# A change to a kernel

A Trainium2 kernel in raw Bass. Each change is traced through the code before it is run; then its result is given, and at the end why.

## The inputs

From the reference program:

~~~python
D_MODEL = 1024
BATCH = 1
SEQ = 512
DEPTH = 1
POOL_WINDOWS = (2, 4, 8, 16)
POOL_GROUPS = len(POOL_WINDOWS)
POOL_GROUP_DIM = D_MODEL // 16
POOL_WIDTH = POOL_GROUPS * POOL_GROUP_DIM
ATTN_PATTERNS = ((128, 1), (512, 4), (2048, 16))
N_ATTN_GROUPS = len(ATTN_PATTERNS)
HEAD_DIM = 64
HEADS_PER_GROUP = 4
N_ATTN_HEADS = N_ATTN_GROUPS * HEADS_PER_GROUP
ATTN_WIDTH = N_ATTN_HEADS * HEAD_DIM
ATTN_OUT_WIDTH = HEADS_PER_GROUP * HEAD_DIM
ROPE_THETA = 10000.0
BLOCK = 128
N_BRANCHES = 2
IN_WIDTH = POOL_WIDTH + 3 * ATTN_WIDTH + N_BRANCHES * D_MODEL
D_FF = ((8 * D_MODEL // 3 + 255) // 256) * 256
N_MOD = 9
EPS = 1e-6
DEPTH_2 = 2
N_MIXERS = 2
N_CONV_LAYERS = (DEPTH_2 + N_MIXERS - 1) // N_MIXERS
N_ATTN_LAYERS = DEPTH_2 // N_MIXERS
CONV_WIDTH = 3
N_HEADS = 16
KV_LATENT = 128
N_IDX_HEADS = 8
IDX_DIM = 64
TOPK_MAX = 256
Q_BLOCK = 128
ATTN_IN_WIDTH = N_HEADS * KV_LATENT + KV_LATENT + N_IDX_HEADS * IDX_DIM + IDX_DIM + N_IDX_HEADS
N_BUCKETS = 32
def setup_inputs(seed=0):
    out = dict(first_inputs(seed))
    for name, value in second_inputs(seed + 1).items():
        if name != "x":
            out[name + "_2"] = value
    return out
def setup_inputs(seed=0):
    import zlib
    import numpy as np
    out = dict(_drawn_inputs(seed))
    spreads = {}
    factors = {'g_norm_ffn1': 4.297,
     'g_norm_mix': 4.205,
     'pool_scale': 2.729,
     'g_norm_ffn2': 4.483,
     'kv_norm_g_2': 8.0,
     'kidx_ln_g_2': 8.0,
     'kidx_ln_b_2': 8.0,
     'router_bg_2': 6.78,
     'router_be_2': 8.0}
    for name, (base, spread) in spreads.items():
        noise = np.random.default_rng([zlib.crc32(name.encode()), seed]).standard_normal(out[name].shape)
        drawn = base * np.exp(spread * noise) if base else spread * noise
        out[name] = __import__('jax').numpy.asarray(drawn.astype(out[name].dtype))
    for name, factor in factors.items():
        out[name] = (out[name] * factor).astype(out[name].dtype)
    return out
~~~

## The kernel

This version passes the check below. Parts that the changes do not touch are left out, as marked.

~~~python
from contextlib import ExitStack
import numpy as np
import concourse.bass as bass
from concourse import mybir
F32 = mybir.dt.float32
I32 = mybir.dt.int32
U32 = mybir.dt.uint32
F32R = mybir.dt.float32r
ALU = mybir.AluOpType
ACT = mybir.ActivationFunctionType
AXX = mybir.AxisListType.X
P = 128
SEQ = 512
D = 1024
KT = D // P
TT = SEQ // P
# ... lines 17 to 41 left out
QUADS = EXPERTS // QUAD
# ... lines 43 to 46 left out
ADA_FIRST = 8
ADA_FFN = 32
ADA_ALL = 36
ADA_STEPS = KT + 1
MIX = 22
PC = {}
# ... lines 53 to 55 left out
    PC[_name] = _at
    _at += _n
N_PARAM = _at
CC = {}
# ... lines 60 to 65 left out
N_KEEP = CC["rot"]
def constants():
# ... lines 68 to 90 left out
    for tile in range(2):
        for half in range(2):
            w = 2 ** (1 + 2 * tile + half)
            at = CC["recip"] + tile * SEQ
# ... lines 95 to 103 left out
class Steps:
    def __init__(self, eng, sem):
        self.eng, self.sem, self.n = eng, sem, 0
    def did(self, ins):
        self.n += 1
        ins.then_inc(self.sem, 1)
    def wait(self):
        self.eng.wait_ge(self.sem, self.n)
def build(nc, A, out):
    with ExitStack() as ctx:
# ... lines 114 to 116 left out
        def sem(name):
            if name not in _sems:
                _sems[name] = ctx.enter_context(nc.semaphore(name))
            return _sems[name]
        H = sb("H", [P, KT, SEQ])
        HT = H[:].rearrange("p k s -> p (k s)").rearrange("p (t d) -> p t d", t=TT)
        with nc.sbuf_tensor("U", [P, KT, SEQ], F32) as U:
# ... lines 124 to 127 left out
        keep = sb("keep", [P, N_KEEP])
        par = sb("par", [P, N_PARAM])
        mod = sb("mod", [P, 72])
        gains = sb("gains", [P, 24])
        gates = sb("gates", [P, 24])
        csil = sb("csil", [P, KT])
# ... lines 134 to 138 left out
        ones = sb("ones", [P, P])
# ... lines 140 to 148 left out
        with nc.sbuf_tensor("arena", [P, 28544], F32) as arena, nc.sbuf_tensor("ring", [P, RING, CHUNK], F32) as ring:
# ... lines 150 to 152 left out
        bank = [ctx.enter_context(nc.psum_tensor(f"bank{i}", [P, 512], F32)) for i in range(8)]
        ident = keep[:, CC["ident"]:CC["ident"] + P]
        causal = keep[:, CC["causal"]:CC["causal"] + P]
        before = keep[:, CC["before"]:CC["before"] + P]
        counting = keep[:, CC["count"]:CC["count"] + 2 * MAX_TURNS]
        lane = keep[:, CC["lane"]:CC["lane"] + P]
        invf = keep[:, CC["invf"]:CC["invf"] + 1]
        def area(at, *shape):
            n = int(np.prod(shape))
            assert at + n <= 28544, (at, shape)
            v = arena[:, at:at + n]
            if len(shape) == 2:
                v = v.rearrange("p (a b) -> p a b", a=shape[0])
            if len(shape) == 3:
                v = v.rearrange("p (a b c) -> p a b c", a=shape[0], b=shape[1])
            return v
        def rounded(at, a, b):
            assert at + a * b <= 28544
            return parts[:, at:at + a * b].rearrange("p (a b) -> p a b", a=a)
        def col(name, i=0):
            return par[:, PC[name] + i:PC[name] + i + 1]
        spread = nc.dram_tensor("bias_spread", [P, HEADS2, 640], F32, kind="Internal").ap()
        scratch = nc.dram_tensor("bias_rows", [HEADS2, 640], F32, kind="Internal").ap()
        lnrows = nc.dram_tensor("ln_rows", [8, D], F32, kind="Internal").ap()
# ... lines 177 to 182 stand in the diff
        UM = (ring_low[:, 4:6].rearrange("p r c -> p (r c)").rearrange("p (k s) -> p k s", k=KT),
              SEL[:].rearrange("p t d -> p (t d)").rearrange("p (k s) -> p k s", k=KT))
        UQ = (ring_low[:, 0:2].rearrange("p r c -> p (r c)").rearrange("p (k s) -> p k s", k=KT), UM[1])
        WHM = rounded(14432, 3, CHUNK)
        WHG = rounded(20576, 1, CHUNK)
# ... lines 188 to 213 left out
        LROW = area(28160, P)
# ... lines 215 to 268 left out
        ROW2 = area(27440, D)
# ... lines 270 to 279 left out
            return (bank[2 * t % 4], bank[2 * t % 4 + 1]) if j == 1 else (bank[t], bank[4 + t])
        def ln_col(j, which, k):
            return col(("ln1_", "ln2_")[j % 2] + which, 8 * (j // 2) + k)
        def tall(w, c0, n):
            return w[:, c0:c0 + n].rearrange("(k p) n -> p k n", p=P)
        def flat(w, k0, nk, c0, n):
# ... lines 286 to 292 stand in the diff
        first = {}
        def outs(stream, name, w, kts):
            first[name] = len(stream)
            n = 0
            for half in range(2):
                for k0 in range(0, kts, 4):
                    n += 1
# ... lines 300 to 314 stand in the diff
            for c in range(FT // 2):
# ... lines 316 to 322 stand in the diff
        mix_at, ada_mix = {}, {}
        for c, n in [(7, 4)] + [(c, 6 + 2 * c) for c in range(7)] + [(8, MIX), (9, MIX)]\
                + [(10 + g, MIX + 2 + 2 * g) for g in range(8)]:
            mix_at[c] = len(stream_a)
            stream_a.append((tall(A["w_in"], 256 * c, 256), KT, 256, "mix_tile", n))
            if 2 <= c < 2 + ADA_ALL - ADA_FFN:
                ada_mix[ADA_FFN + c - 2] = len(stream_a)
                ada_chunks(1)
        first["branch"] = len(stream_a)
        stream_a.append((flat(A["w_pool_branch"], 0, 2, 0, 1024), 2, 1024, "merge_ab", 8))
        stream_a.append((flat(A["w_attn_branch"], 0, 2, 0, 1024), 2, 1024, "merge_ab", 8))
        outs(stream_a, "mix_out", A["w_out"], KT)
        ffn_stream(1)
        first["conv"] = len(stream_a)
        for j in range(4):
            for which, at in enumerate((1024, 2048, 0)):
                stream_a.append((tall(A["conv_w_in"], at + 256 * j, 256), KT, 256,
                                 ("conv_c", "conv_h", "conv_b")[which], 2 * j + 2))
        outs(stream_a, "conv_out", A["conv_w_out"], KT)
        first["dsa"] = 0
        for n, c in enumerate((8, 9, 10)):
            stream_b.append((tall(A["attn_w_in"], 256 * c, 256 if c < 10 else 200), KT, 256 if c < 10 else 200,
                             ("qi_mm", "qi_mm", "kv_mm")[n], (1, 3, 2)[n]))
        for c in range(8):
            stream_b.append((tall(A["attn_w_in"], 256 * c, 256), KT, 256, "dsa_q", 2 * c + 2))
# ... lines 348 to 353 stand in the diff
                return (n - first["mix"]) % 4
            if n < first["branch"]:
                return 2 + (n - mix_at[10]) % 2
            if n < first["ffn1"]:
                return (2, 0, 3, 1, 4, 5)[n - first["branch"]]
            return (n - first["ffn1"]) % RING
        def slot_b(n):
            if n < 3:
                return n
            return 4 - n % 2 if n < first["dsa_out"] else (n - first["dsa_out"]) % RING
        slots = {"a": [slot_a(n) for n in range(len(stream_a))], "b": [slot_b(n) for n in range(len(stream_b))]}
        held, loads = [None] * RING, [0] * RING
        freed, count, last_use = {"a": [], "b": []}, {"a": [], "b": []}, {}
        for which in "ab":
            for n, slot in enumerate(slots[which]):
                if which == "a" and n == first["branch"]:
                    held[0], held[1], held[4], held[5] = [("mix_tile", MIX + v) for v in (14, 16, 16, 16)]
                if which == "b" and n == first["dsa_out"]:
                    held[0], held[1], held[2], held[5] = [("dsa_q", v) for v in (16, 16, 16, 14)]
                freed[which].append(held[slot])
                held[slot] = streams[which][n][3:]
                loads[slot] += 1
                count[which].append(loads[slot])
            last_use[which] = list(held)
        splits, split_at = [], {}
        for name, which, ns in [
                ("ffn0", "a", [ffn_at(0, c) + w for c in range(FT // 2) for w in range(2)]),
                ("ffn0_out", "a", range(first["ffn0_out"], first["ffn0_out"] + 12)),
                ("mix", "a", [mix_at[c] for c in (0, 1, 2, 3, 4, 5, 6, 8, 9)]),
                ("gates", "a", [mix_at[10 + g] for g in range(8)]),
                ("mix_out", "a", range(first["mix_out"], first["mix_out"] + 4)),
# ... lines 385 to 392 left out
        tiles_at, n_ = {}, 0
# ... lines 394 to 436 left out
        def chunk(which, n):
            _, nk, cols, _, _ = streams[which][n]
            return wview(slots[which][n], nk, cols)
        def landed(eng, which, n, more=0):
            eng.wait_ge(sem(f"w_{slots[which][n]}"), 16 * count[which][n] + more)
# ... lines 442 to 450 left out
        def _(sp):
# ... lines 452 to 461 left out
            for n in range(len(stream_a)):
                if n == 2:
                    sp.dma_start(xtok, A["x"].rearrange("a (t p) d -> p (a t) d", p=P)).then_inc(sem("x_in"), 16)
# ... lines 465 to 468 left out
            for layer in range(2):
                used = last_use["ab"[layer]]
# ... lines 471 to 478 left out
                sp.wait_ge(sem("t_low"), tiles_at[name] + (2 * HEADS2 if layer else KT))
# ... lines 480 to 508 left out
        def _(pool):
# ... lines 510 to 514 left out
            pool.dma_start(posi, A["positions"][0].partition_broadcast(P)).then_inc(sem("rows"), 16)
            pool.wait_ge(sem("ffn_a"), 2)
            for l in range(2):
# ... lines 518 to 521 left out
                pool.dma_start(rbias[:, l, 0:GROUPS], A["router_bg"][l].partition_broadcast(P)).then_inc(sem("rows"), 16)
                pool.dma_start(rbias[:, l, GROUPS:72], A["router_be"][l].partition_broadcast(P)).then_inc(sem("rows"), 16)
            pool.dma_start(kvg[:], A["kv_norm_g"][0].partition_broadcast(P)).then_inc(sem("rows"), 16)
            pool.dma_start(lng[:], A["kidx_ln_g"][0].partition_broadcast(P)).then_inc(sem("rows"), 16)
            pool.dma_start(lnb[:], A["kidx_ln_b"][0].partition_broadcast(P)).then_inc(sem("rows"), 16)
            pool.wait_ge(sem("side_out"), 1)
            pool.dma_start(lnrows.rearrange("v (k p) -> (v k) p", p=P), LROW[0:64]).then_inc(sem("ln_vectors"), 16)
# ... lines 529 to 532 left out
            for name, dst in (("rot", rotm), ("mod4", mod4)):
                pool.dma_start(dst, A["consts"][:, CC[name]:CC[name] + P]).then_inc(mixc, 16)
# ... lines 535 to 539 left out
            st.wait()
            for g in range(4):
                r = 64 * (g % 2)
                pool.dma_start(wpool[r:r + 64, g // 2, r:r + 64], A["w_pool"][g]).then_inc(sem("wpool"), 16)
# ... lines 544 to 548 left out
            st.wait()
            N = slice(16, 528)
            st.did(pool.tensor_tensor(PS2[:, :, N], PB[:, :, N], PB[:, :, 15:527], ALU.add))
            st.wait()
            st.did(pool.tensor_tensor(PS4[:, :, N], PS2[:, :, N], PS2[:, :, 14:526], ALU.add))
            st.wait()
            st.did(pool.tensor_tensor(PD[0:64, 0], PS2[0:64, 0, N], PRC[0:64, 0], ALU.mult))
            st.wait()
            st.did(pool.tensor_tensor(PD[64:P, 0], PS4[64:P, 0, N], PRC[64:P, 0], ALU.mult))
            st.wait()
            st.did(pool.tensor_tensor(PS2[:, 1, N], PS4[:, 1, N], PS4[:, 1, 12:524], ALU.add))
            st.wait()
            st.did(pool.tensor_tensor(PD[0:64, 1], PS2[0:64, 1, N], PRC[0:64, 1], ALU.mult))
            st.wait()
            st.did(pool.tensor_tensor(PS4[64:P, 1, N], PS2[64:P, 1, N], PS2[64:P, 1, 8:520], ALU.add))
            st.wait()
            st.did(pool.tensor_tensor(PD[64:P, 1], PS4[64:P, 1, N], PRC[64:P, 1], ALU.mult))
            st.wait()
            pool.tensor_tensor(PD, PD, PB[:, :, N], ALU.subtract).then_inc(sem("pool_d"), 1)
            for layer in range(2):
# ... lines 569 to 576 left out
                for t in range(TT):
                    if t == 0:
                        st.wait()
                    pool.tensor_tensor(HT[:, t], HT[:, t], ROWS[:, 1], ALU.add).then_inc(sem("resid"), 1)
                if layer == 0:
# ... lines 582 to 585 left out
                    pool.dma_start(RB[0:BUCKETS], A["rel_bias"]).then_inc(sem("bias_dma"), 16)
# ... lines 587 to 597 left out
                    st.wait()
# ... lines 599 to 603 left out
        def _(act):
            st = Steps(act, sem("act_step"))
            A_ = nc.scalar.activation
            act.dma_start(par[:], A["params"]).then_inc(sem("par"), 16)
            act.dma_start(keep[:], A["consts"][:, 0:N_KEEP]).then_inc(sem("keep"), 16)
            def evac(dst, src, s):
                A_(dst, src, ACT.Copy).then_inc(sem(s), 1)
            act.wait_ge(sem("par"), 16)
            A_(csil[:], par[:, PC["c"]:PC["c"] + KT], ACT.Silu).then_inc(sem("csil"), 1)
            act.wait_ge(sem("x_in"), 16)
# ... lines 614 to 616 left out
            for k in range(KT):
                act.wait_ge(sem("x_tp"), k + 1)
                evac(H[:, k], bank[k % 4][:], "x_h")
            def weights_high(i, j=None, more=0):
                which, n = splits[i]
                landed(act, which, n, more)
                if i >= WBUF and high_free(i):
                    s, v = high_free(i)
                    act.wait_ge(sem(s), v if j is None else j)
                buf, nk, cols = high(i)
                A_(buf, ring[:, slots[which][n], 0:nk * cols], ACT.Copy).then_inc(sem("w_high"), 1)
            def tile_high(dst, src):
                A_(dst, src, ACT.Copy).then_inc(sem("t_high"), 1)
            def out_high(name, kts, rhs, dst, ready, norm_no=None):
                n = 2 * -(-kts // 4)
                for q in range(n):
# ... lines 633 to 646 left out
                    if q == n // 2 + 1 and norm_no is not None:
                        squares(norm_no, range(4))
            def squares(i, tiles):
                for k in tiles:
                    act.wait_ge(sem("h"), 8 * (i - 1) + k + 1)
                    A_(U[:, k], H[:, k], ACT.Square).then_inc(sem("squares"), 1)
            def norm(i, shift, split=False):
                if i == 0:
                    act.wait_ge(sem("pool_step"), 4)
                    st.wait()
                A_(small[:, 56:57], epsc[:, 0:1], ACT.Sqrt)
                if i:
                    squares(i, range(4, KT))
                    act.wait_ge(sem("sumsq"), i)
                A_(small[:, 48:52], bank[0][:, 0:4] if i else small[:, 60:64], ACT.Sqrt, scale=1.0 / D,
                   bias=epsc[:, 0:1]).then_inc(sem("root"), 1)
                if i == 0:
                    weights_high(0)
# ... lines 665 to 670 stand in the diff
                        A_(UP[0][:, k], U[:, k], ACT.Identity, bias=shift(k)).then_inc(sem("t_high"), 1)
                        continue
                    A_(U[:, k], U[:, k], ACT.Identity, bias=shift(k)).then_inc(sem("u"), 1)
                    if k:
                        act.wait_ge(sem("u"), k)
                        tile_high(UM[0][:, k - 1], U[:, k - 1])
                if i == 1:
                    act.wait_ge(sem("u"), KT)
                    tile_high(UM[0][:, KT - 1], U[:, KT - 1])
            def ffn(i):
                a, silu, base, s0 = sem("ffn_a"), sem("ffn_silu"), FT * i, split_at[f"ffn{i}"]
                def tile(j, r):
                    act.wait_ge(a, j + (base + 1))
                    dst = G[:, j] if isinstance(j, int) else G[:, bass.ds(j, 1)].rearrange("p a s -> p (a s)")
# ... lines 685 to 689 left out
                with act.Fori(0, 3) as it:
                    for r in range(3):
                        more = it * (16 if i else 32)
                        weights_high(s0 + 4 + 2 * r, it * 6 + (base + 2 * r + 2), more)
                        for s in range(2):
                            tile(it * 6 + (2 + 2 * r + s), s)
                        weights_high(s0 + 5 + 2 * r, it * 6 + (base + 2 * r + 4), more)
# ... lines 697 to 730 left out
            def moe(l):
                A_(BEFORE, before, ACT.Copy).then_inc(sem("moe_ge"), 1)
                A_(ONES, ones[:], ACT.Copy).then_inc(sem("moe_ge"), 1)
# ... lines 734 to 757 left out
                def turned(i):
                    for p in range(2):
                        act.wait_ge(sem("turn_tp"), i * 2 + (p + 1))
                        evac(HM[:, p], bank[p][:, 256:384], "turn_ht")
# ... lines 762 to 778 left out
                rows_low(i0)
                one_turn(i0, True)
                act.wait_ge(sem("moe_plan"), l + 1)
                n = last_turn(act, l)
                with act.Fori(i0 + 1, n) as i:
                    one_turn(i, True)
# ... lines 785 to 791 stand in the diff
            A_(sinT, TB[:, 0], ACT.Sin).then_inc(sem("tables"), 1)
            A_(cosT, TB[:, 1], ACT.Sin).then_inc(sem("tables"), 1)
            weights_high(split_at["mix"] + 1)
            weights_high(split_at["mix"] + 2)
            for m in range(MIX):
                act.wait_ge(sem("mix_tile"), m + 1)
                src = bank[m % 4][:]
                if m < 4:
                    evac(V[:, 0, m], src[:, 0:256], "mix_evac")
                elif m < 6:
                    evac(PB[:, m - 4, 16:528], src, "mix_evac")
                elif m < 12:
                    act.wait_ge(sem("tables"), 2)
                    evac(Q[:, m - 6], src, "mix_evac")
                elif m < 18:
                    evac(K[:, m - 12], src, "mix_evac")
                else:
                    evac(V[:, 1:3, m - 18], src.rearrange("p (g n) -> p g n", g=2), "mix_evac")
# ... lines 810 to 861 left out
            def residual(g):
                act.wait_ge(sem("side_tp"), g + 2)
# ... lines 864 to 911 left out
            for i in range(len(units) + 3):
# ... lines 913 to 923 left out
                if i >= 3:
                    u = i - 3
                    n = (units[u][0] + 1) * P
                    if u % 2 == 0:
                        act.wait_ge(sem("att_tp"), ATT["tp"] + u + 1)
# ... lines 929 to 934 left out
            act.wait_ge(sem("att_tp"), ATT["tp"] + 64)
# ... lines 936 to 941 left out
        def _(dve):
            st = Steps(dve, sem("dve_step"))
            TSc, STT, TTn = nc.vector.tensor_scalar, nc.vector.scalar_tensor_tensor, nc.vector.tensor_tensor
            def seq(ins):
                st.did(ins)
                st.wait()
            dve.wait_ge(sem("par"), 16)
            dve.wait_ge(sem("csil"), 1)
            def ada(n, a, r, more=0, buf=AC):
                landed(dve, "a", n, more)
                if not isinstance(a, int) or a >= ADA_FIRST:
                    dve.wait_ge(sem("ada_mm"), a - 1)
                elif a >= 4:
                    dve.wait_ge(sem("ada_mm"), a - 3)
                w = chunk("a", n)
                for k in range(KT):
                    acc = buf[:, r % 2, k % 2]
                    if k < 2:
                        i = TSc(acc, w[:, k], csil[:, k:k + 1], None, ALU.mult)
                    else:
                        if k % 2 == 0:
                            dve.wait_ge(sem("ada_step"), steps_before(a) + k)
                        i = STT(out=acc, in0=w[:, k], scalar=csil[:, k:k + 1], in1=acc, op0=ALU.mult, op1=ALU.add)
                    i.then_inc(sem("ada_step"), 1)
                dve.wait_ge(sem("ada_step"), steps_before(a) + KT)
                TTn(buf[:, r % 2, 0], buf[:, r % 2, 0], buf[:, r % 2, 1], ALU.add).then_inc(sem("ada_step"), 1)
            def ada_mod(a, r, at=4):
                dve.wait_ge(sem("ada_mm"), a + 1)
                if isinstance(a, int):
                    dst, b = mod[:, 2 * a:2 * a + 2], par[:, PC["b_ada"] + 2 * a:PC["b_ada"] + 2 * a + 2]
                else:
                    dst, b = mod[:, bass.ds(a * 2, 2)], par[:, bass.ds(a * 2 + PC["b_ada"], 2)]
                TTn(dst, bank[at + r % 2][:, 0:2 * P:P], b, ALU.add).then_inc(sem("ada_mod"), 1)
# ... lines 975 to 982 left out
            def weights_low(i, j=None):
                dve.wait_ge(sem("w_high"), (i if j is None else j) + 1)
                n = slots[splits[i][0]][splits[i][1]]
                buf, nk, cols = high(i)
                TTn(ring_low[:, n, 0:nk * cols], ring[:, n, 0:nk * cols], buf.bitcast(F32), ALU.subtract)\
                    .then_inc(sem("w_low"), 1)
            def tile_low(m, pair, at, src):
                dve.wait_ge(sem("t_high"), m + 1)
                TTn(pair[1][:, at], src, pair[0][:, at].bitcast(F32), ALU.subtract).then_inc(sem("t_low"), 1)
            def out_low(name, kts, rhs, pair, first_half, presum=None, idle=None, half_at=None):
                n = 2 * -(-kts // 4)
                m = tiles_at[name]
                for q in range(n):
# ... lines 996 to 1007 left out
                    if presum is not None and q == min(n // 2 + 2, n - 1):
                        dve.wait_ge(sem("squares"), 8 * presum - 4)
                        st.did(TTn(U[:, 0], U[:, 0], U[:, 1], ALU.add))
                        st.did(TTn(U[:, 2], U[:, 2], U[:, 3], ALU.add))
                        st.wait()
                        TTn(U[:, 0], U[:, 0], U[:, 2], ALU.add).then_inc(sem("presum"), 1)
            def roots(i):
                dve.wait_ge(sem("root"), i + 1)
                seq(nc.vector.reciprocal(small[:, 52:56], small[:, 48:52]))
# ... lines 1017 to 1024 stand in the diff
                    high_part = UP[0][:, k].bitcast(F32)
                    if shift is None:
                        i = TTn(UP[1][:, k], U[:, k], high_part, ALU.subtract)
                    else:
                        i = STT(out=UP[1][:, k], in0=U[:, k], scalar=shift(k), in1=high_part,
                                op0=ALU.add, op1=ALU.subtract)
                    i.then_inc(sem("t_low"), 1)
                for k in range(KT):
                    STT(out=U[:, k], in0=H[:, k], scalar=gain(k), in1=bank[6][:],
                        op0=ALU.mult, op1=ALU.mult).then_inc(sem("normed"), 1)
                    if parts_of and k:
                        rest(k - 1)
                if parts_of:
                    rest(KT - 1)
            def ffn(i):
                b, g, silu, base, s0 = sem("ffn_b"), sem("ffn_g"), sem("ffn_silu"), FT * i, split_at[f"ffn{i}"]
                def tile(j, r):
                    dve.wait_ge(silu, j + (base + 1))
                    dve.wait_ge(b, j + (base + 1))
                    dst = G[:, j] if isinstance(j, int) else G[:, bass.ds(j, 1)].rearrange("p a s -> p (a s)")
                    TTn(dst, bank[2 * (r % 2) + 1][:], dst, ALU.mult).then_inc(g, 1)
                def some_ada(c, it, which):
# ... lines 1047 to 1053 stand in the diff
                    now = None if it is None else it * 6
                    n = 3 if c in (0, 10) else 2
                    for s in range(2):
                        if i == 0:
                            some_ada(c, it, range(1, n) if s else range(1))
                        if s_next[s] is not None:
                            weights_low(s_next[s], None if it is None else it * 6 + s_next[s])
                        j = 2 * c + s
                        tile(j if it is None else it * 6 + j, s)
                pair(0, None, (s0 + 2, s0 + 3))
                with dve.Fori(0, 3) as it:
                    for r in range(3):
                        pair(1 + r, it, (s0 + 4 + 2 * r, s0 + 5 + 2 * r))
                pair(10, None, (s0 + 22, None))
                if i == 0:
                    ada_mod(ADA_FFN - 1, ADA_FFN - 1)
                    dve.wait_ge(sem("ada_mod"), ADA_FFN)
# ... lines 1071 to 1074 left out
                    st.wait()
                out_low(f"ffn{i}_out", FT, lambda k: G[:, k], UP,
                        lambda: gated_add(f"ffn{i}_out", 6, 16 * i, 0), 1 + 2 * i, None if i else angles)
            def bank_ready(name, n, half, d):
                if half and d < 3:
                    dve.wait_ge(sem("out_bank"), 3 * OUTS.index(name) + d + 1)
                else:
                    dve.wait_ge(sem(name + "_used"), n * (half + 1))
            def gated_add(name, n, gate, half):
# ... lines 1084 to 1088 left out
            def deep_add(j, t, half, src):
                n = 4 * j + (4 + t if half else t) + 1
                h = HT[:, t, 512 * half:512 * half + 512]
                STT(out=h, in0=h, scalar=ALPHA, in1=src, op0=ALU.mult, op1=ALU.add).then_inc(sem("ht"), 1)
                dve.wait_ge(sem("ht"), n)
                st.did(nc.vector.bn_stats(BNS[:, t, 6 * half:6 * half + 6], h))
            def moments(j, t):
                st.wait()
                nc.vector.bn_aggr(MV[:, t], BNS[:, t]).then_inc(sem("mv"), 1)
            def normal(j, t):
                dve.wait_ge(sem("sd"), 4 * j + t + 1)
                seq(nc.vector.reciprocal(RS[:, t:t + 1], SD[:, t:t + 1]))
                TSc(HT[:, t], HT[:, t], MV[:, t, 0:1], RS[:, t:t + 1], ALU.subtract, ALU.mult).then_inc(sem("xn"), 1)
# ... lines 1102 to 1113 left out
            def token_rest(j, t):
                dve.wait_ge(sem("xt"), 2 * j + t + 1)
                TTn(XTL[:, :, P * t:P * t + P], HT[:, t].rearrange("p (k a) -> p k a", k=KT),
                    XTH[:, t].rearrange("p (k a) -> p k a", k=KT).bitcast(F32), ALU.subtract).then_inc(sem("xt_low"), 1)
# ... lines 1118 to 1136 left out
            def angles():
# ... lines 1138 to 1143 left out
                seq(TSc(k1, k1, big, None, ALU.subtract))
                c1 = 6.28125
                c2 = float(np.float32(np.round((2 * np.pi - c1) * 2 ** 22) / 2 ** 22))
                c3 = float(2 * np.pi - c1 - c2)
                for c in (c1, c2, c3):
                    seq(STT(out=ang, in0=k1, scalar=-c, in1=ang, op0=ALU.mult, op1=ALU.add))
                top = 3.1415925
                seq(TSc(k1, ang, float(np.pi / 2), None, ALU.add))
                seq(TSc(turn, k1, float(np.pi), float(-2 * np.pi), ALU.is_gt, ALU.mult))
# ... lines 1153 to 1173 stand in the diff
            weights_low(split_at["mix"])
            for k in range(KT):
                if k < KT - 1:
                    dve.wait_ge(sem("v_mm"), k + 1)
                else:
                    dve.wait_ge(sem("mix_tile"), 4)
                tile_low(tiles_at["mix"] + k, UM, k, U[:, k])
# ... lines 1181 to 1183 left out
            for r in range(12):
# ... lines 1185 to 1188 left out
                if r % 2 == 0 and r // 2 <= ADA_ALL - ADA_FFN:
                    a = ADA_FFN + r // 2
                    if a < ADA_ALL:
                        ada(ada_mix[a], a, a, buf=AC_MIX)
                    if a > ADA_FFN:
                        ada_mod(a - 1, a - 1, 6)
# ... lines 1195 to 1198 left out
                st.wait()
                TTn(t, RT[:, 0], RT[:, 1], ALU.add).then_inc(sem("rope"), 1)
                dve.wait_ge(sem("rope"), r + 1)
            dve.wait_ge(sem("ada_mod"), ADA_ALL)
            modulated_gates(2)
            st.wait()
            dve.wait_ge(sem("pool_d"), 1)
            dve.wait_ge(sem("yp"), 2)
            def masked(p):
# ... lines 1208 to 1221 left out
                for s in range(2):
                    u = 2 * p + s
                    st.wait()
# ... lines 1225 to 1248 left out
            for d in range(KT):
# ... lines 1250 to 1254 left out
                st.wait()
# ... lines 1256 to 1273 left out
            st.wait()
# ... lines 1275 to 1296 left out
            dve.wait_ge(sem("side_out"), 9)
            deep_out("conv_out", 2, 0, 0)
            layer_norm(0, lambda t: deep_out("conv_out", 2, 0, 1, (t,)))
            def moe(l):
# ... lines 1301 to 1328 left out
                st.wait()
# ... lines 1330 to 1344 left out
                TTn(dif, best2, best1, ALU.subtract).then_inc(sem("moe_m"), 1)
# ... lines 1346 to 1359 left out
                def picked(i, now):
                    for j in range(2):
                        TTn(EQ[:, j], lanes4, over_lanes(now[:, 4 * j:4 * j + 4]), ALU.is_equal).then_inc(made, 1)
# ... lines 1363 to 1382 left out
                st.wait()
# ... lines 1384 to 1403 left out
                st.wait()
# ... lines 1405 to 1414 left out
                def next_picks(i):
                    dve.wait_ge(sem("turn_oht"), i)
                    b = BASE[:, i:i + 1] if isinstance(i, int) else BASE[:, bass.ds(i, 1)]
                    TSc(NOW, PICK, b, None, ALU.subtract).then_inc(sem("turn_now"), 1)
# ... lines 1419 to 1424 left out
                def rest(i):
                    for h in range(2):
                        dve.wait_ge(sem("turn_yh"), i * 2 + (h + 1))
                        STT(out=YL[:, h], in0=bank[4 + h][:], scalar=WL, in1=YH[:, h].bitcast(F32),
                            op0=ALU.mult, op1=ALU.subtract).then_inc(sem("turn_yl"), 1)
# ... lines 1430 to 1479 left out
            st.wait()
# ... lines 1481 to 1488 left out
            st.wait()
            for t in range(TT):
                st.did(nc.vector.tensor_reduce(DS[:, 200 + t:201 + t], KI[:, t, 0:64], AXX, ALU.add))
            st.wait()
# ... lines 1493 to 1495 left out
            st.wait()
# ... lines 1497 to 1509 left out
            st.wait()
            for t in range(TT):
                st.did(TTn(KI[:, t, 64:128], KI[:, t, 0:64], lnb[:], ALU.add))
            st.wait()
# ... lines 1514 to 1533 left out
            st.wait()
            for r in range(TOPK // 8):
# ... lines 1536 to 1540 left out
                st.wait()
# ... lines 1542 to 1544 left out
                st.wait()
            TSc(CAUSAL[:, 0], causal, -1.0, None, ALU.mult).then_inc(sem("mask"), 1)
            nc.vector.tensor_copy(IDENT[:, 0], ident).then_inc(sem("mask"), 1)
# ... lines 1548 to 1553 left out
            for i in range(len(units) + 8):
                if i < len(units):
# ... lines 1556 to 1558 left out
                    dve.wait_ge(sem("att_mm"), ATT["mm"] + i + 1)
                    if i >= 4:
                        dve.wait_ge(sem("att_tp"), ATT["tp"] + i - 3)
# ... lines 1562 to 1567 left out
                if i >= 3 and i % 2 == 0 and i - 3 < len(units):
                    u = i - 3
                    n = (units[u][0] + 1) * P
                    dve.wait_ge(sem("att_tp"), ATT["tp"] + u + 1)
# ... lines 1572 to 1575 left out
                for g in given_at(i - 1):
# ... lines 1577 to 1580 left out
                    if g == 14:
                        for k in range(4):
                            tile_low(tiles_at["dsa_out"] + k, UP, out_slot("dsa_out", 0) + k, Q2[:, k])
# ... lines 1584 to 1586 left out
            out_low("dsa_out", HEADS2, lambda k: Q2[:, k], UP, lambda: deep_out("dsa_out", 4, 2, 0), half_at=6)
# ... lines 1588 to 1590 left out
        def _(pe):
            mm, tp = nc.tensor.matmul, nc.tensor.transpose
            pe.wait_ge(sem("pool_step"), 1)
            def ada(a, r, at=4, buf=AC, half=None):
                pe.wait_ge(sem("ada_step"), steps_before(a) + ADA_STEPS)
                if not isinstance(a, int) or a >= 2:
                    pe.wait_ge(sem("ada_mod"), a - 1)
                for j in range(2):
# ... lines 1599 to 1614 stand in the diff
                    x = mm(bank[0][:, t:t + 1], U[:, k, P * t:P * t + P], ones[:, 0:1],
                           start=(first_ and t == 0), stop=(k == KT - 1 and t == TT - 1))
                if k == KT - 1:
                    x.then_inc(sem("sumsq"), 1)
            def rstd(i):
                for t in range(TT):
                    pe.wait_ge(sem("diag"), TT * i + t + 1)
                    x = mm(bank[6][:, P * t:P * t + P], ones[:], diag[:, t], start=True, stop=True)
                x.then_inc(sem("rstd"), 1)
            def norm(i):
                for k in range(5, KT):
# ... lines 1626 to 1646 stand in the diff
                           start=first_ and n == 0, stop=last_ and n == 2)
                return i
            def ffn(i):
                a, b, g, base, s0 = sem("ffn_a"), sem("ffn_b"), sem("ffn_g"), FT * i, split_at[f"ffn{i}"]
                def pair(c, r, it):
                    for s in range(2):
                        if it is not None or r > 0:
                            pe.wait_ge(g, c * 2 + (base + s - 1))
                        if s == 0 and it is None and r == 0:
                            pe.wait_ge(sem("w_low"), s0 + 2)
                        if it is None and r == s == 0:
                            for k in range(KT):
                                pe.wait_ge(sem("t_low"), tiles_at[f"ffn{i}"] + k + 1)
                                for which, sm in enumerate((a, b)):
                                    x = passes(bank[which][:], both(s0 + which), (k, slice(0, P)),
                                               (UP[0][:, k], UP[1][:, k]), k == 0, k == KT - 1)
                                    if k == KT - 1:
                                        x.then_inc(sm, 1)
                        for which, sm in enumerate((a, b)) if it is not None or r + s else ():
# ... lines 1666 to 1668 left out
                            for k in range(KT):
                                x = passes(bank[2 * s + which][:], w, (k, slice(P * s, P * s + P)),
                                           (UP[0][:, k], UP[1][:, k]), k == 0, k == KT - 1)
                            x.then_inc(sm, 1)
                        if i == 0:
                            for a_ in (ada_of(r)[1:] if s else ada_of(r)[:1]):
                                ada(a_ if it is None else it * 6 + a_, a_)
# ... lines 1676 to 1681 left out
                if i == 0:
                    pe.wait_ge(sem("ada_mod"), ADA_FFN)
                outproj(f"ffn{i}_out", FT, UP, 1 + 2 * i)
            def outproj(name, kts, x, norm_no=None):
                i, t = split_at[name], tiles_at[name]
                n = -(-kts // 4)
                def product(half, c, k, d):
                    q = half * n + c
                    at = 4 * (q % 2) + k - 4 * c
                    return passes(bank[4 * half + d][:], both(i + q), (k - 4 * c, slice(P * d, P * d + P)),
                                  (x[0][:, at], x[1][:, at]), k == 0, k == kts - 1)
                for half in range(2):
                    for c in range(n):
                        tiles = range(4 * c, min(4 * c + 4, kts))
                        pe.wait_ge(sem("w_low"), i + half * n + c + 1)
                        if half == 0 or c < n - 1:
                            for k in tiles:
                                pe.wait_ge(sem("t_low"), t + k + (half * kts if kts > KT else 0) + 1)
# ... lines 1700 to 1705 left out
                        pe.wait_ge(sem("t_low"), t + kts + (kts if kts > KT else 0))
# ... lines 1707 to 1715 left out
            def token_output(name, kts, x, turn, logits):
                i, tl, n = split_at[name], tiles_at[name], kts // 4
                def product(half, c, k, t):
                    q = half * n + c
                    at = out_slot(name, q) + k - 4 * c
# ... lines 1721 to 1725 left out
                def ready(half, c):
                    pe.wait_ge(sem("w_low"), i + half * n + c + 1)
                    pe.wait_ge(sem("t_low"), tl + 4 * c + 4 + (kts if half and kts > KT else 0))
# ... lines 1729 to 1769 left out
            def rot(r):
# ... lines 1771 to 1776 left out
                mm(bank[4 + r % 2][:], rotm, src, start=True, stop=True).then_inc(sem("rot"), 1)
# ... lines 1778 to 1787 left out
            for m in range(4, MIX):
                pe.wait_ge(sem("mix_evac"), m - 3)
                if m < 18:
                    c, j = (m - 4) // 2, m % 2
                    pe.wait_ge(sem("w_low"), split_at["mix"] + c + 1)
                    for k in range(KT):
                        if m == 4:
                            pe.wait_ge(sem("t_low"), tiles_at["mix"] + k + 1)
# ... lines 1796 to 1813 left out
            for k in range(2):
                mm(bank[6 + k][:], wpool[:, k], PD[:, k], start=True, stop=True).then_inc(sem("yp_mm"), 1)
            def scores(p):
                hp, c = p // CLASSES, p % CLASSES
                pe.wait_ge(sem("att_s"), 2 * p)
                for g in range(3):
                    for s in range(2):
                        R = slice(64 * s, 64 * s + 64)
# ... lines 1822 to 1885 left out
            def residual(g):
                pe.wait_ge(sem("normed"), 32)
                if g >= 2:
                    pe.wait_ge(sem("side_out"), g)
                for k in range(4):
                    x = tp(bank[6 + g % 2][:, P * k:P * k + P], U[:, 4 * (g % 2) + k, P * (g // 2):P * (g // 2) + P], ident)
                x.then_inc(sem("side_tp"), 1)
            for j in range(4):
                for s in range(2):
# ... lines 1895 to 1898 left out
                    if d == 0:
                        pe.wait_ge(sem("w_low"), split_at["conv"] + 2)
                        for k in range(KT):
                            pe.wait_ge(sem("t_low"), tiles_at["conv"] + k + 1)
# ... lines 1903 to 1917 left out
            pe.wait_ge(sem("side_out"), 9)
            pe.wait_ge(sem("rows"), 16 * 12)
            token_output("conv_out", KT, UP, lambda t: turn_tokens(0, t), lambda t: logits_of(0, t))
            def moe(l):
# ... lines 1922 to 1967 left out
                def turn(i):
                    for p in range(2):
                        pe.wait_ge(sem("turn_h"), i * 2 + (p + 1))
                        tp(bank[p][:, 256:384], HB[:, p], ident).then_inc(sem("turn_tp"), 1)
# ... lines 1972 to 2013 left out
                landed = 16 * (QUADS * l + 1)
# ... lines 2015 to 2019 left out
                landed = 16 * QUADS * (l + 1)
# ... lines 2021 to 2055 left out
            qi(1, chunk("b", 1), 0).then_inc(sem("qi_mm"), 1)
            qi(2, chunk("b", 1), P).then_inc(sem("qi_mm"), 1)
# ... lines 2058 to 2069 left out
            for j in range(2):
                for k in range(KT):
                    pe.wait_ge(sem("t_high"), tiles_at["dsa_q"] + k + 1)
                    for n in range(2):
                        mm(query_bank(j)[:], w[n][:, k, P * j:P * j + P], UQ[0][:, k], start=(k == n == 0), stop=False)
            for j in range(2):
                for k in range(KT):
                    pe.wait_ge(sem("t_low"), tiles_at["dsa_q"] + k + 1)
# ... lines 2078 to 2091 left out
            for qb in range(1, TT):
                for h in range(IDX_HEADS):
# ... lines 2094 to 2097 left out
                    R = slice(64 * (h % 2), 64 * (h % 2) + 64)
# ... lines 2099 to 2159 left out
def kernel(**inputs):
# ... lines 2161 to 2165 left out
    arrays, A = {}, {}
    def give(name, a):
        a = _np.ascontiguousarray(a)
        arrays[f"in_{name}"] = a
        A[name] = nc.dram_tensor(f"in_{name}", a.shape, _mybir.dt.from_np(a.dtype), kind="ExternalInput").ap()
# ... lines 2171 to 2183 left out
~~~

## The check

Each version is built for the chip and then run in the instruction-level simulator with its race detector on. The run must end, and the outputs must be finite and agree with the reference within bounds. A version can fail by a data race, a semaphore race, a deadlock, NaN or inf, wrong values, a read of memory that it has not written, or a refusal by the build. The simulator fills memory that was never written with NaN and refuses most reads of bytes that still belong to an earlier tile.

## Change 1, to the kernel above

~~~diff
--- before.py
+++ after.py
@@ -177,6 +177,8 @@
         xtok = area(0, TT, D)
         G = area(0, FT, SEQ)
         AC = area(11264, 2, 2, 256)
+        AROW = area(11264, 512)
+        CZ = area(11776, KT, 32)
         UP = (rounded(12288, KT, SEQ), rounded(16384, KT, SEQ))
         UP_MIX = (rounded(4096, KT, SEQ), rounded(9728, KT, SEQ))
         WHI = rounded(20480, WBUF, CHUNK)
@@ -286,7 +288,7 @@
             return w[k0 * P:(k0 + nk) * P, c0:c0 + n].rearrange("(k p) n -> p k n", p=P)
         stream_a, stream_b = [], []
         def ffn_at(i, c):
-            return first[f"ffn{i}"] + (2 * c if i else (0 if c == 0 else 5 + 4 * (c - 1)))
+            return first[f"ffn{i}"] + (2 * c if i else (0 if c == 0 else 7 + 4 * (c - 1)))
         def ada_of(c):
             a = ADA_FIRST + (0 if c == 0 else 3 + 2 * (c - 1))
             return list(range(a, a + (3 if c in (0, 10) else 2)))
@@ -300,15 +302,18 @@
                     nk = min(4, kts - k0)
                     stream.append((flat(w, k0, nk, 512 * half, 512), nk, 512, name + "_used", n))
         first["ada"] = 0
+        ada_first = (0, 1, 2, 3, 4, 5, 8, 9)
         def ada_chunks(n):
             for _ in range(n):
                 a = first["ada"]
-                used = ("ada_mm", a + 1) if a < ADA_FIRST and a % 2 else ("ada_step", steps_before(a) + 8)
-                stream_a.append((tall(A["w_ada"], 256 * a, 256), KT, 256, *used))
+                if a < ADA_FIRST:
+                    stream_a.append((flat(A["w_ada"], 2 * (a % 4), 2, D * (1 - a // 4), D), 2, D, "ada_mm", a + 1))
+                else:
+                    stream_a.append((tall(A["w_ada"], 256 * a, 256), KT, 256, "ada_step", steps_before(a) + 8))
                 first["ada"] += 1
         def steps_before(a):
-            return ADA_STEPS * (a // 2) if isinstance(a, int) and a < ADA_FIRST else a * ADA_STEPS - ADA_STEPS * (ADA_FIRST // 2)
-        ada_chunks(ADA_FIRST)
+            return a * ADA_STEPS - ADA_STEPS * ADA_FIRST
+        ada_chunks(ADA_FIRST - 2)
         def ffn_stream(i):
             first[f"ffn{i}"] = len(stream_a)
             w = A[f"w_ffn{i + 1}_in"]
@@ -316,7 +321,7 @@
                 stream_a.append((tall(w, 256 * c, 256), KT, 256, "ffn_a", FT * i + 2 * c + 2))
                 stream_a.append((tall(w, FF + 256 * c, 256), KT, 256, "ffn_b", FT * i + 2 * c + 2))
                 if i == 0:
-                    ada_chunks(3 if c in (0, 10) else 2)
+                    ada_chunks(5 if c == 0 else 3 if c == 10 else 2)
             outs(stream_a, f"ffn{i}_out", A[f"w_ffn{i + 1}_out"], FT)
         ffn_stream(0)
         first["mix"] = len(stream_a)
@@ -348,6 +353,8 @@
         outs(stream_b, "dsa_out", A["attn_w_out"], HEADS2)
         streams = {"a": stream_a, "b": stream_b}
         def slot_a(n):
+            if 6 <= n < 10:
+                return (2, 3, 0, 1)[n - 6]
             if n < first["mix"]:
                 return n % RING
             if n < mix_at[10]:
@@ -665,6 +672,8 @@
                     weights_high(1)
                 if i == 1:
                     weights_high(split_at["mix"])
+                if i == 0:
+                    act.wait_ge(sem("ada_mod"), ADA_FIRST)
                 for k in range(KT):
                     act.wait_ge(sem("normed"), 8 * i + k + 1)
                     if split:
@@ -785,7 +794,7 @@
                 one_turn(n, False)
             norm(0, lambda k: mod[:, k:k + 1], True)
             act.wait_ge(sem("side_tp"), 1)
-            evac(LROW[0:64], bank[7][0:64, 0:P], "side_out")
+            evac(LROW[0:64], bank[7][0:64, 64:64 + P], "side_out")
             ffn(0)
             norm(1, lambda k: mod[:, 24 + k:25 + k])
             act.wait_ge(sem("angles"), 1)
@@ -1017,8 +1026,7 @@
                 for t in range(TT):
                     TSc(diag[:, t], ident, small[:, 52 + t:53 + t], None, ALU.mult).then_inc(sem("diag"), 1)
             def norm(i, gain, parts_of=None, shift=None):
-                if i:
-                    roots(i)
+                roots(i)
                 dve.wait_ge(sem("rstd"), i + 1)
                 def rest(k):
                     dve.wait_ge(sem("t_high"), tiles_at[parts_of] + k + 1)
@@ -1047,7 +1055,7 @@
                     for m in which:
                         a = ada_of(c)[m]
                         now = a if it is None else it * 6 + a
-                        ada(ffn_at(0, c) + 2 + m, now, a, 0 if it is None else it * 32)
+                        ada(ffn_at(0, c) + (2 if c else 4) + m, now, a, 0 if it is None else it * 32)
                         if a > ADA_FIRST:
                             ada_mod(now - 1, a - 1)
                 def pair(c, it, s_next):
@@ -1153,21 +1161,38 @@
                 seq(TTn(k1, k1, turn, ALU.add))
                 seq(TSc(k1, k1, top, -top, ALU.min, ALU.max))
                 TSc(ang, ang, top, -top, ALU.min, ALU.max).then_inc(sem("angles"), 1)
-            for a in range(0, ADA_FIRST, 2):
-                ada(a, a, a // 2)
-                for done in (a - 2, a - 1) if a else ():
-                    ada_mod(done, done)
-                if a == 4:
-                    dve.wait_ge(sem("keep"), 16)
-                    roots(0)
-            for done in (ADA_FIRST - 2, ADA_FIRST - 1):
-                ada_mod(done, done)
-            dve.wait_ge(sem("ada_mod"), ADA_FIRST)
+            st.did(nc.vector.memset(CZ, 0.0))
+            st.wait()
+            nc.vector.tensor_copy(CZ[:, :, 0:1], csil[:].unsqueeze(2)).then_inc(sem("ada_cz"), 1)
+            def vector(v):
+                dve.wait_ge(sem("ada_mm"), 4 * v + 4)
+                if v:
+                    dve.wait_ge(sem("ada_mod"), 4)
+                for h in range(2):
+                    nc.vector.tensor_copy(AROW[64 * h:64 * h + 64], bank[4 + h][64 * h:64 * h + 64, :])\
+                        .then_inc(sem("ada_row"), 1)
+                dve.wait_ge(sem("ada_sum"), v + 1)
+                c = KT * (1 - v)
+                TTn(mod[:, c:c + KT], bank[7][:, 16 * v:16 * v + KT], par[:, PC["b_ada"] + c:PC["b_ada"] + c + KT], ALU.add)\
+                    .then_inc(sem("ada_mod"), 4)
+            dve.wait_ge(sem("keep"), 16)
+            roots(0)
+            vector(0)
+            dve.wait_ge(sem("ada_mod"), 4)
             modulated_gains(0)
+            dve.wait_ge(sem("rstd"), 1)
             st.wait()
+            for k in range(KT):
+                STT(out=U[:, k], in0=H[:, k], scalar=gains[:, k:k + 1], in1=bank[6][:],
+                    op0=ALU.mult, op1=ALU.mult).then_inc(sem("normed"), 1)
             weights_low(0)
             weights_low(1)
-            norm(0, lambda k: gains[:, k:k + 1], "ffn0", lambda k: mod[:, k:k + 1])
+            vector(1)
+            dve.wait_ge(sem("ada_mod"), ADA_FIRST)
+            for k in range(KT):
+                dve.wait_ge(sem("t_high"), tiles_at["ffn0"] + k + 1)
+                STT(out=UP[1][:, k], in0=U[:, k], scalar=mod[:, k:k + 1], in1=UP[0][:, k].bitcast(F32),
+                    op0=ALU.add, op1=ALU.subtract).then_inc(sem("t_low"), 1)
             ffn(0)
             gated_add("ffn0_out", 6, 0, 1)
             norm(1, lambda k: gains[:, 8 + k:9 + k])
@@ -1599,16 +1624,25 @@
                     x = mm(bank[at + r % 2][:, P * j:P * j + P], buf[:, (r if half is None else half) % 2, 0, P * j:P * j + P],
                            ones[:], start=True, stop=True)
                 x.then_inc(sem("ada_mm"), 1)
-            def ada_columns(a):
-                landed(pe, "a", a)
-                if a >= 2:
-                    pe.wait_ge(sem("ada_mod"), a - 1)
-                w = chunk("a", a)
-                for j in range(2):
-                    for k in range(KT):
-                        x = mm(bank[4 + a % 2][:, P * j:P * j + 1], w[:, k, P * j:P * j + P], csil[:, k:k + 1],
-                               start=(k == 0), stop=(k == KT - 1))
+            def ada_rows(a):
+                landed(pe, "a", ada_first[a])
+                if a == 4:
+                    pe.wait_ge(sem("ada_row"), 2)
+                w = chunk("a", ada_first[a])
+                for half in range(2):
+                    for k in range(2):
+                        at = 32 * (2 * half + k)
+                        x = mm(bank[4 + half][at:at + 32, :], CZ[:, 2 * (a % 4) + k], w[:, k, 512 * half:512 * half + 512],
+                               start=(a % 4 == 0), stop=(a % 4 == 3))
                 x.then_inc(sem("ada_mm"), 1)
+            def ada_sums(v):
+                for half in range(2):
+                    pe.wait_ge(sem("ada_row"), 2 * v + half + 1)
+                    R = slice(64 * half, 64 * half + 64)
+                    for q in range(4):
+                        c = 16 * v + 4 * half + q
+                        x = mm(bank[7][:, c:c + 1], AROW[R, P * q:P * q + P], ones[R, 0:1], start=True, stop=True)
+                x.then_inc(sem("ada_sum"), 1)
             def sums(i, k, first_, ready, n):
                 pe.wait_ge(sem(ready), n)
                 for t in range(TT):
@@ -1626,21 +1660,25 @@
                     sums(i, k, k == 0, "squares", 8 * (i - 1) + k + 1)
                 rstd(i)
             pe.wait_ge(sem("csil"), 1)
-            for a in range(0, ADA_FIRST, 2):
-                ada(a, a, half=a // 2)
-                ada_columns(a + 1)
-                if a == 2:
-                    pe.wait_ge(sem("x_in"), 16)
-                    pe.wait_ge(sem("keep"), 16)
-                    for k in range(KT):
-                        if k >= 4:
-                            pe.wait_ge(sem("x_h"), k - 3)
-                        for t in range(TT):
-                            i = tp(bank[k % 4][:, P * t:P * t + P], xtok[:, t, P * k:P * k + P], ident)
-                        i.then_inc(sem("x_tp"), 1)
-                if a == 4:
-                    rstd(0)
-                    tp(bank[7][0:64, 0:P], par[:, PC["ln1_g"]:PC["ln1_g"] + 64], ident).then_inc(sem("side_tp"), 1)
+            pe.wait_ge(sem("ada_cz"), 1)
+            ada_rows(0)
+            ada_rows(1)
+            pe.wait_ge(sem("x_in"), 16)
+            pe.wait_ge(sem("keep"), 16)
+            for k in range(KT):
+                if k >= 4:
+                    pe.wait_ge(sem("x_h"), k - 3)
+                for t in range(TT):
+                    i = tp(bank[k % 4][:, P * t:P * t + P], xtok[:, t, P * k:P * k + P], ident)
+                i.then_inc(sem("x_tp"), 1)
+            ada_rows(2)
+            ada_rows(3)
+            rstd(0)
+            tp(bank[7][0:64, 64:64 + P], par[:, PC["ln1_g"]:PC["ln1_g"] + 64], ident).then_inc(sem("side_tp"), 1)
+            ada_sums(0)
+            for a in range(4, ADA_FIRST):
+                ada_rows(a)
+            ada_sums(1)
             def passes(o, w, cols, x, first_, last_):
                 for n, (a, b) in enumerate(((w[0], x[0]), (w[0], x[1]), (w[1], x[0]))):
                     i = mm(o, a[:, cols[0], cols[1]], b,
~~~

### Trace

1. Hunks in order.
- `AROW = area(11264, 512)` and `CZ = area(11776, KT, 32)` are laid over `AC`.
- `ffn_at` starts its later pairs at 7 instead of 5.
- `ada_chunks`: the first eight entries become row chunks (`flat`, 2 k-tiles by 1024) freed by `ada_mm`; `steps_before` changes; six are queued before `ffn_stream(0)` and five at c = 0.
- `slot_a`: entries 6..9 take slots 2, 3, 0, 1.
- ACT: a wait on `ada_mod` >= 8 in `norm(0)`; `LROW` is taken from columns 64.. of bank 7.
- DVE `norm` always calls `roots`; the `some_ada` index moves; the start becomes `CZ`, `vector(0)`, `vector(1)` and an inlined norm.
- PE: `ada_rows` (banks 4, 5), `ada_sums` (bank 7), a new prologue.

2. Arena. `AC` holds 2*2*256 = 1024 words, 11264 to 12288. `AROW` ends at 11776 and `CZ` ends at 12032, so no bytes outside the old `AC` are claimed. Could `ada(8)` overwrite `AROW` under a read? DVE first passes `dve.wait_ge(sem("ada_mod"), ADA_FIRST)`, which needs `vector(1)`, which waited for `ada_sum` >= 2. `CZ` is last read before `ada_mm` 8, and `vector(1)` waited for 8. Both reuses are ordered.

3. Stream indices. a = 0..5 sit at 0..5; `first["ffn0"]` = 6; entries 6, 7 are the c = 0 pair; a = 6..10 are 8..12. For c = 1, `ffn_at` = 6 + 7 = 13, with a = 11, 12 at 15, 16. For c = 0, `some_ada` uses 6 + 4 + m = 10, 11, 12 for a = 8, 9, 10. `ada_first` gives 8 and 9 for a = 6, 7. The old code also reached 13 at c = 1 (8 + 5), so the later stream keeps its positions.

4. Slots. `UM`, `held[5]` and the six-entry slot tuple point to RING = 6 (its definition is left out). Formerly the c = 0 weights were entries 8, 9 in slots 2, 3; now entries 6, 7 take 2, 3 and a = 6, 7 take 0, 1 as before. Entry 10 takes 4, 11 takes 5, 12 takes 0, 13 takes 1. Twelve entries per Fori trip give two loads per slot, matching `it * 32`. Freed conditions: entry 6 at `ada_mm` 3, 7 at 4, 8 at 1, 9 at 2, 10 at 5, 11 at 6, 12 at 7, 13 at 8. Each names the chunk that held that slot.

5. Semaphore values. `ada_rows` gives 8 increments of `ada_mm`, and the two `vector` calls give 4 + 4 of `ada_mod`. Then PE `ada(8)` waits for `ada_step` 0 + 9 and `ada_mod` 7; DVE `ada_mod(8)` waits for `ada_mm` 9. `steps_before(8)` = 0, `steps_before(9)` = 9. The counts join. An increment of 4 on a DVE instruction is unusual: the Trainium skill's overview says compute semaphores step by 1. All waits (4, 7, 8) are thresholds, so the arithmetic holds; whether the builder objects is not shown.

6. Is there a cycle at the start? DVE does `CZ`, then waits for `keep` and `root`. Of DVE, PE needs only `ada_cz` for rows 0, 1, then the transposes, whose evacuation by ACT precedes `root`. PE rows 2, 3 need entries 2, 3 only. `rstd(0)` needs `diag`, made by `roots(0)` before `vector(0)`. `vector(0)` needs `ada_mm` 4, already issued. `ada_sums(0)` needs `ada_row` 1, 2. Rows 4, 5 use entries 4, 5; rows 6, 7 use entries 8, 9, free by `ada_mm` 4. ACT runs `weights_high(0)` and `(1)` before its new wait, so DVE's `weights_low(0)` and `(1)` finish before `vector(1)`. `vector(1)` raises `ada_mod` to 8 and releases ACT, whose `t_high` feeds the last DVE loop. No cycle.

7. Values. For a = 0..3 the chunk is rows 256a.. and columns 1024..2047, that is `mod` 8..15; `vector(0)` writes c = 8. For a = 4..7 it is columns 0..1023, and `vector(1)` writes c = 0. `CZ[:, 2 * (a % 4) + k]` is [128, 32] with csil in column 0 and zeros elsewhere, the memset closed by `st.wait()` before the copy. The output is [32, 512] at partitions 0 and 32 of bank 4, and 64 and 96 of bank 5. `ada_sums` adds the 64 rows of each half; q gives column 4*half + q, matching `mod`. Shapes and indices agree.

8. Do the four open groups clear each other's bits? In bank 4, k = 0 and k = 1 both start at a % 4 == 0. The skill's PSUM page gives the zero region as the bank times the written 32-partition quadrants, and each output is exactly one quadrant. The quadrants are independent, so a = 1..3 accumulate correctly. The TensorE page permits output starts 0/32/64/96; N = 512 fills one bank.

9. Does starting each `ada_sums` column spoil its neighbours or the transposed LN rows at bank 7 columns 64..191? A start clears bits, not data. The removed `ada_columns` likewise started column P after column 0 in one bank, and DVE then read both. The sums use columns 0..7 and 16..23, disjoint from the transpose. The ACT copy follows its `ada_mod` 8 wait, so it cannot meet `ada_sums(1)` or DVE's bank 7 reads.

10. Bank reuse. `ada_rows(4)` waits for `ada_row` 2, so banks 4, 5 have been copied out. `vector(1)` overwrites `AROW` only after `ada_mod` 4, which follows `ada_sum` 1. `ada_sums(1)` writes bank 7 after `ada_row` 3, issued after DVE's first bank 7 read completed. PE `ada(8)` enters bank 4 at `ada_mod` >= 7, reached only at 8. Each is closed.

11. Suspicion: in `ada_sums`, half 0 uses rows 0..63 and half 1 rows 64..127, both writing all 128 partitions of bank 7. The skill's PSUM page says different row tiles must not write one bank at the same time. Between the halves PE waits for `ada_row` 2v + 2, which orders it after DVE's second copy but not formally after the half 0 matmuls. That copy moves 512 PSUM columns, about 632 cycles or 0.66 us by the VectorE formula, while half 0 is four one-column products started once the first copy finishes. They normally separate in time, but no semaphore proves it. This stays as a residual hazard, on one engine's in-order queue.

12. New norm. `normed` gets 8 increments after `rstd` 1. `gains` is made after `ada_mod` 4, and the `st.wait()` precedes the STT loop; the body of `modulated_gains` is left out, but its scale vector is `mod` 8..15, now complete. ACT reads `mod[:, k]` only after 8. `t_low` gets 8 increments, each after its own `t_high`. `roots(0)` runs once, since DVE `norm(0)` is gone, and `roots(1)` still runs inside `norm(1)`.

13. Weighing. No certain fault is found: indices, slots, counts and bank hand-offs join. The riskiest new access is the `ada_sums` pair of row tiles in bank 7, kept apart in practice by `pe.wait_ge(sem("ada_row"), 2 * v + half + 1)`; next are the increment of 4 and the output start at partition 96. The forecast is a pass, with a PSUM conflict as the main alternative.

Verdict before the run: it passes the check (chance of passing: 70 in 100).

### Result

The version failed with a data race.

~~~text
PsumBankConflict: PSUM bank conflict (core 0): PE WRITE(bank7) and the earlier PE WRITE(bank7) both use PSUM bank 7, partitions 0-31, and nothing orders them: the earlier instruction is PE instruction #57 and engine PE is only synchronized with PE instructions through #48. PSUM collision: two Tensor Engine matmuls from different row tiles (stationary operands at SBUF partitions 0 and 64, tiling mode 64x128) write the same PSUM bank quadrant (partitions 0-127 and 0-127) without ordering. The PE array runs different row tiles of one tiling mode concurrently; on trn2 this is NRT error 1004 (PSUM_COLLISION) at 4 or more fp32 columns per matmul and silently wrong sums at 1-2 columns.
Prior Instruction I-6193 :  PE Matmult out=[dt.float32@bank7_set+3:[[512, 128], [1, 1]]] in=[dt.float32@ones_set:[[128, 64], [1, 1]], dt.float32@arena_set+11648:[[28544, 64], [1, 128]]] start_tensor_calc=True stop_tensor_calc=True tile_size=(64, 128) tile_position=(0, 0) 
Current Instruction I-6195 :  PE Matmult wait:S[ada_row]>=2 out=[dt.float32@bank7_set+4:[[512, 128], [1, 1]]] in=[dt.float32@ones_set+8192:[[128, 64], [1, 1]], dt.float32@arena_set+1838080:[[28544, 64], [1, 128]]] start_tensor_calc=True stop_tensor_calc=True tile_size=(64, 128) tile_position=(64, 0) 
~~~

## Trying a fix

Step 11 found this: instruction #57 (I-6193, bank7 column 3) is half 0's last product, and I-6195 (column 4) half 1's first; PE is synchronized only through #48. Half 1 must wait for half 0's completion, so `ada_sum` should count each half.

~~~diff
--- before.py
+++ after.py
@@ -1172,5 +1172,5 @@
                     nc.vector.tensor_copy(AROW[64 * h:64 * h + 64], bank[4 + h][64 * h:64 * h + 64, :])\
                         .then_inc(sem("ada_row"), 1)
-                dve.wait_ge(sem("ada_sum"), v + 1)
+                dve.wait_ge(sem("ada_sum"), 2 * v + 2)
                 c = KT * (1 - v)
                 TTn(mod[:, c:c + KT], bank[7][:, 16 * v:16 * v + KT], par[:, PC["b_ada"] + c:PC["b_ada"] + c + KT], ALU.add)\
@@ -1639,9 +1639,11 @@
                 for half in range(2):
                     pe.wait_ge(sem("ada_row"), 2 * v + half + 1)
+                    if half:
+                        pe.wait_ge(sem("ada_sum"), 2 * v + 1)
                     R = slice(64 * half, 64 * half + 64)
                     for q in range(4):
                         c = 16 * v + 4 * half + q
                         x = mm(bank[7][:, c:c + 1], AROW[R, P * q:P * q + P], ones[R, 0:1], start=True, stop=True)
-                x.then_inc(sem("ada_sum"), 1)
+                    x.then_inc(sem("ada_sum"), 1)
             def sums(i, k, first_, ready, n):
                 pe.wait_ge(sem(ready), n)
~~~

Each half's last product now raises `ada_sum`, and half 1 waits for 1 or 3, which covers half 0. DVE waits for 2 and 4. The second call's half 0 stays behind the first call through `ada_row` 3, which follows DVE's wait for 2. Half 0 needs nothing from half 1, so no cycle arises. The remaining risk is a later fault in the new norm or the stream that the early stop hid. Chance of passing: 82 in 100.

The patched version passed the check.

The run confirms that the wait for half 0's own increment removes the conflict and that the new `ada_sum` counts join; the patched version was not run on a chip. This cures the fault. It gives up the overlap of the two row tiles within `ada_sums`.

## Why change 1 failed

The PSUM page leaves the order of row tiles that share a bank to software, so TensorE's queue order does not supply it. A semaphore wait does so only if it follows the first tile's completion. Before the change, the prologue's `ada` and `ada_columns` contracted over all 128 partitions, so no row tiles arose there.

On trn2 the sums themselves can come out wrong: the PSUM page measured error 1004 at four or more columns and silently wrong sums at 1-2; these products have one column.

The trace in hindsight. Step 11 found the fault and let it go: "They normally separate in time, but no semaphore proves it." It let a delay, and "one engine's in-order queue", stand for ordering, although the rule that it cited asks for synchronization and the printed half 0 carried no increment. The start that the estimate assumes, "once the first copy finishes", is not in the code either: in the first call `rstd(0)` and the transpose come before `ada_sums(0)` in PE's queue, so both copies may be done before half 0 starts.

Step 9 asked about bank 7 and checked columns, start bits and the ACT copy, but not the row tile of the operands. Step 13 then wrote "kept apart in practice" and forecast a pass.

The increment of 4 (step 5) and the output at partition 96 (step 8) still stand in the patched version, which passed the check; step 9's claim that starts clear bits, not data, agrees with the PSUM page.

To carry over. When matmuls of different row tiles of one tiling mode, here with operands at partitions 0-63 and 64-127, write the same quadrants of one PSUM bank, look for a wait that depends on the first row tile's own completion or an explicit drain on PE between them, or give each row tile its own bank; a wait on another engine's copy that does not itself follow the first tile, or a time estimate, does not order the two writes.
